# A change to a kernel

A Trainium2 kernel in Tile. Each change is traced through the code before it is run; then its result is given, and at the end why.

## The inputs

From the reference program:

~~~python
D_MODEL = 1024
BATCH = 1
SEQ = 256
DEPTH = 1
N_MIXERS = 3
N_MEM = 256
MIX_WIDTH = (3 * D_MODEL) // 4
XATTN_HEADS = 4
XATTN_WIDTH = D_MODEL - MIX_WIDTH
XATTN_HEAD_DIM = XATTN_WIDTH // XATTN_HEADS
CAT_WIDTH = MIX_WIDTH + XATTN_WIDTH
S5_GROUP = 16
S5_GROUPS = MIX_WIDTH // S5_GROUP
S5_STATE = 64
S5_DT_MIN = 1e-3
S5_DT_MAX = 1e-1
S5_IN = MIX_WIDTH
ML_HEADS = 4
ML_QK = MIX_WIDTH // 2
ML_DQK = ML_QK // ML_HEADS
ML_DV = MIX_WIDTH // ML_HEADS
ML_CONV = 4
ML_CHUNK = 64
ML_IN = 2 * ML_QK + 2 * MIX_WIDTH + 2 * ML_HEADS
RET_HEADS = 4
RET_QK = MIX_WIDTH // 2
RET_DQK = RET_QK // RET_HEADS
RET_DV = MIX_WIDTH // RET_HEADS
RET_CHUNK = 128
RET_IN = 2 * RET_QK + 2 * MIX_WIDTH
ROPE_BASE = 10000.0
N_EXPERTS = 32
TOP_K = 4
D_EXPERT = D_MODEL
SWIGLU_LIMIT = 7.0
SWIGLU_ALPHA = 1.702
MOE_BLOCK = 256
DEEPNORM_ALPHA = (2.0 * DEPTH) ** 0.25
DEEPNORM_BETA = (8.0 * DEPTH) ** -0.25
LN_EPS = 1e-5
kernel_name = 'hybrid_s5_mlstm_retention_moe_deepnorm'
~~~

The reference program's inputs, by name, type and shape:

~~~text
x: float32 [1, 256, 1024]
mem: float32 [1, 256, 1024]
positions: int32 [1, 256]
mem_w_k: float32 [1024, 256]
mem_w_v: float32 [1024, 256]
l0_w_in: float32 [1024, 1024]
l0_s5_a_re: float32 [48, 64]
l0_s5_a_im: float32 [48, 64]
l0_s5_log_dt: float32 [48]
l0_s5_b_re: float32 [48, 64, 16]
l0_s5_b_im: float32 [48, 64, 16]
l0_s5_c_re: float32 [48, 16, 64]
l0_s5_c_im: float32 [48, 16, 64]
l0_s5_d: float32 [768]
l0_s5_w_glu: float32 [768, 768]
l0_s5_b_glu: float32 [768]
l1_w_in: float32 [1024, 2568]
l1_ml_conv_q: float32 [4, 384]
l1_ml_conv_k: float32 [4, 384]
l1_ml_b_i: float32 [4]
l1_ml_b_f: float32 [4]
l1_ml_norm_g: float32 [768]
l2_w_in: float32 [1024, 2560]
l2_ret_norm_g: float32 [768]
l3_w_in: float32 [1024, 1024]
l3_s5_a_re: float32 [48, 64]
l3_s5_a_im: float32 [48, 64]
l3_s5_log_dt: float32 [48]
l3_s5_b_re: float32 [48, 64, 16]
l3_s5_b_im: float32 [48, 64, 16]
l3_s5_c_re: float32 [48, 16, 64]
l3_s5_c_im: float32 [48, 16, 64]
l3_s5_d: float32 [768]
l3_s5_w_glu: float32 [768, 768]
l3_s5_b_glu: float32 [768]
w_out: float32 [1, 1024, 1024]
ln1_g: float32 [1, 1024]
ln1_b: float32 [1, 1024]
ln2_g: float32 [1, 1024]
ln2_b: float32 [1, 1024]
router_w: float32 [1, 1024, 32]
router_b: float32 [1, 32]
exp_w_gu: float32 [1, 32, 1024, 2048]
exp_b_gu: float32 [1, 32, 2048]
exp_w_down: float32 [1, 32, 1024, 1024]
exp_b_down: float32 [1, 32, 1024]
~~~

## The kernel

This version passes the check below. Parts that the changes do not touch are left out, as marked.

~~~python
import math
from contextlib import ExitStack
import concourse.bass as bass
import concourse.tile as tile
from concourse import mybir
from concourse.masks import make_identity
from concourse._compat import with_exitstack
F32 = mybir.dt.float32
I32 = mybir.dt.int32
U32 = mybir.dt.uint32
AF = mybir.ActivationFunctionType
ALU = mybir.AluOpType
AX = mybir.AxisListType
P = 128
D = 1024
NT = 256
KT = D // P
MIX = 768
NG, NS, NH = 48, 64, 16
Q, NC = 8, 32
NE = 32
CAP = 64
ALPHA = 2.0 ** 0.25
LN_EPS = 1e-5
MISS = 8192.0
NBIG = 22
# ... lines 27 to 32 left out
RND = 12582912.0
# ... lines 34 to 64 left out
    dbg=lambda name, ap: None,
):
    nc = tc.nc
    V, S, PE, G, SP = nc.vector, nc.scalar, nc.tensor, nc.gpsimd, nc.sync
    keep = ctx.enter_context(tc.tile_pool(name="keep", bufs=1))
    big = ctx.enter_context(tc.tile_pool(name="big", bufs=NBIG))
    psum = ctx.enter_context(tc.tile_pool(name="psum", bufs=8, space=bass.MemoryType.PSUM))
    dram = ctx.enter_context(tc.tile_pool(name="dram", bufs=1, space=bass.MemoryType.DRAM))
    pre = ExitStack()
    prep = pre.enter_context(tc.tile_pool(name="pre", bufs=1))
    def big_tile(name):
        return big.tile([P, 2048], F32, tag="big", name=name)
    def bank(name):
        return psum.tile([P, 512], F32, tag="ps", name=name)
    def small(name, shape=(P, NG), dt=F32):
        return prep.tile(list(shape), dt, tag=name, name=name)
    def keep_t(name, shape, dt=F32):
        return keep.tile(list(shape), dt, tag=name, name=name)
    last_of = {}
    def pin(ins):
        key = (ins.ins.engine, id(nc.cur_bb.bb))
        if key in last_of:
            tc.add_manual_dep(
                ins.ins, last_of[key],
                mybir.DependencyInfo(mybir.DependencyClass.NoSync, mybir.DependencyReason.DATA), reason="order",
            )
        last_of[key] = ins.ins.name
        return ins
    class Ordered:
        def __init__(self, eng):
            self.eng = eng
        def __getattr__(self, name):
            f = getattr(self.eng, name)
            return f if name == "dma_start" else lambda *a, **k: pin(f(*a, **k))
    S = Ordered(S)
    V = Ordered(V)
    def mm(o, lhsT, rhs, start, stop, shared=False):
        pin(PE.matmul(o, lhsT, rhs, start=start, stop=stop, skip_group_check=shared))
    def tr(o, in_, idn=None):
        pin(PE.transpose(o, in_, ident if idn is None else idn))
    def tt(o, x0, x1, op, eng=None):
        return (eng or V).tensor_tensor(out=o, in0=x0, in1=x1, op=op)
    def ts(o, x0, s1, op0, s2=None, op1=ALU.bypass, eng=None):
        return (eng or V).tensor_scalar(out=o, in0=x0, scalar1=s1, scalar2=s2, op0=op0, op1=op1)
    def stt(o, x0, s, x1, op0, op1):
        return V.scalar_tensor_tensor(out=o, in0=x0, scalar=s, in1=x1, op0=op0, op1=op1)
    ones = keep_t("ones", (P, P))
    V.memset(ones, 1.0)
    ident = keep_t("ident", (P, P))
    make_identity(nc, ident)
    def busy(n):
        ps = bank("busy") if n else None
        for _ in range(n):
            mm(ps[:, 0:P], ones, ones, True, True)
# ... lines 119 to 128 left out
    x_sb = big_tile("x_sb").rearrange("p (i d) -> p i d", i=2)
# ... lines 130 to 164 left out
    for hf, eng in ((0, V.tensor_copy), (1, S.copy)):
# ... lines 166 to 184 left out
    dbg("@xT", None)
    def transposed(name, src):
        t = big_tile(name).rearrange("p (k n) -> p k n", k=KT)
        for i in range(2):
            for k4 in range(2):
                ps = bank(f"{name}{i}{k4}")
                for k in range(4):
                    kt = 4 * k4 + k
                    tr(ps[:, P * k : P * k + P], src[:, i, kt * P : (kt + 1) * P])
                S.copy(t[:, 4 * k4 : 4 * k4 + 4, i * P : (i + 1) * P], ps.rearrange("p (k n) -> p k n", k=4))
        return t
# ... lines 196 to 214 left out
    def together(*chains):
        chains = list(chains)
        while chains:
            chains = [c for c in chains if next(c, chains) is not chains]
    dt, mag, tmp = small("dt"), small("mag"), small("tmp")
    den, num, co_re, co_im = small("den"), small("num"), small("co_re"), small("co_im")
    def denominator():
        yield tt(den, lam_re, lam_re, ALU.mult)
        yield tt(tmp, lam_im, lam_im, ALU.mult)
        yield tt(den, den, tmp, ALU.add)
        yield V.reciprocal(den, den)
    together(dve_exp(dt, par[:, 2, :], "ea"), denominator())
    ang, kf, r1, r2, sgn = small("ang"), small("kf"), small("r1"), small("r2"), small("sgn")
    sn, cs, kh, dl = small("sn"), small("cs"), small("kh"), small("dl")
    def series(o, coef, last):
        yield ts(o, r2, coef[-1], ALU.mult)
        for ck in coef[-2:0:-1]:
            yield stt(o, o, ck, r2, ALU.add, ALU.mult)
        yield stt(o, o, coef[0], last, ALU.add, ALU.mult)
# ... lines 234 to 244 left out
        for _ in range(6):
# ... lines 246 to 252 left out
    def sign():
        for _ in range(3):
            yield
        yield ts(kh, kf, 0.5, ALU.mult, RND, ALU.add)
        yield ts(kh, kh, RND, ALU.subtract, -2.0, ALU.mult)
        yield tt(kh, kh, kf, ALU.add)
        yield tt(kh, kh, kh, ALU.mult)
        yield ts(sgn, kh, -2.0, ALU.mult, 1.0, ALU.add)
    def magnitude():
        yield tt(dl, dt, lam_re, ALU.mult)
        yield from dve_exp(mag, dl, "eb")
    together(angle(), sign(), magnitude())
    def cmul(o_re, o_im, x_re, x_im, y_re, y_im, t1, t2):
        tt(t1, x_re, y_re, ALU.mult)
        tt(t2, x_im, y_im, ALU.mult)
        tt(o_re, t1, t2, ALU.subtract)
        tt(t1, x_re, y_im, ALU.mult)
        tt(t2, x_im, y_re, ALU.mult)
        tt(o_im, t1, t2, ALU.add)
# ... lines 272 to 286 left out
    for n in (1, 2, 4):
        top = [apw[:, k, n : n + 1, :].to_broadcast([P, n, NG]) for k in range(2)]
        cmul(
            apw[:, 0, n + 1 : 2 * n + 1, :], apw[:, 1, n + 1 : 2 * n + 1, :],
            apw[:, 0, 1 : n + 1, :], apw[:, 1, 1 : n + 1, :], top[0], top[1], t1[:, 0:n, :], t2[:, 0:n, :],
        )
    tab = [bank("tab0")[:, 0 : (Q + 1) * NG], bank("tab1")[:, 0 : (Q + 1) * NG]]
    S.copy(tab[0], apw[:, 0].rearrange("p k g -> p (k g)"))
    S.mul(tab[1], apw[:, 1].rearrange("p k g -> p (k g)"), sga)
    tab = [t.rearrange("p (k g) -> p g k", g=NG) for t in tab]
    ca, cb = mats(
        "cab", lambda h: rawc[:, h].rearrange("g q p -> g (q p)"),
        lambda o, v: S.mul(o, v, sgc), lambda o, v, pq: S.mul(o, v, sgc[pq]),
    )
    ca_pad = pad[1]
    G.memset(ca_pad[:, 768:784], 0.0)
    bbt = big_tile("bbt")
    bba, bbb = (bbt[:, 768 * k : 768 * k + 768].rearrange("p (g h) -> p g h", h=NH) for k in range(2))
    tt(bba, ba, co_re.unsqueeze(2).to_broadcast([P, NG, NH]), ALU.mult)
    tt(ba, bb_, co_im.unsqueeze(2).to_broadcast([P, NG, NH]), ALU.mult)
    tt(bba, bba, ba, ALU.add)
    for q in range(2):
        S.copy(bbb[64 * q : 64 * q + 64], bba[64 - 64 * q : P - 64 * q])
    dbg("apw", apw)
    dbg("@M1A", None)
    ptmp = [big_tile(f"ptmp{k}") for k in range(2)]
    def power(name, j, k0, m):
        gs = slice(16 * j, 16 * j + 16)
        o = big_tile(name)
        for dst, mat, tb in ((o, m[0], tab[0]), (ptmp[j % 2], m[1], tab[1])):
            tt(
                dst.rearrange("p (g k h) -> p g k h", g=16, k=Q),
                mat[:, gs, :].unsqueeze(2).to_broadcast([P, 16, Q, NH]),
                tb[:, gs, k0 : k0 + Q].unsqueeze(3).to_broadcast([P, 16, Q, NH]), ALU.mult,
            )
        tt(o, o, ptmp[j % 2], ALU.add, G)
        return [o[:, P * g : P * g + P] for g in range(16)]
    m1p = sum((power(f"m1p{j}", j, 0, (bba, bbb)) for j in range(3)), [])
    dbg("@LD", None)
# ... lines 326 to 331 left out
    for kt in range(KT):
        for q in range(6):
            mm(
                ups[q // 2][:, NT * (q % 2) : NT * (q % 2) + NT], win[kt][:, P * q : P * q + P], xT[:, kt, :],
                kt == 0 and q % 2 == 0, kt == KT - 1, True,
            )
    ut = big_tile("ut")[:, 0:1536].rearrange("p (q s c) -> p q s c", q=6, s=Q)
    for b in range(3):
        S.copy(
            ut[:, 2 * b : 2 * b + 2].rearrange("p q s c -> p q c s"),
            ups[b].rearrange("p (q c s) -> p q c s", q=2, s=Q),
        )
    ud = dram.tile([MIX, NT], F32, tag="ud", name="ud")
# ... lines 345 to 354 left out
    def proj(name, o, lhs_of, rhs_of):
        ps = bank(name)
        for q in range(2):
            for kt in range(KT):
                mm(ps[:, NT * q : NT * q + NT], lhs_of(q, kt), rhs_of(q, kt), kt == 0, kt == KT - 1)
        S.copy(o, ps.rearrange("p (q n) -> p q n", q=2))
    proj("qps", xqT, lambda q, kt: win[kt][:, MIX + P * q : MIX + P * q + P], lambda q, kt: xT[:, kt, :])
    dbg("@M1B", None)
    m1t = []
    for j in range(3):
        t = big_tile(f"m1t{j}")
        for g4 in range(4):
            ps = bank(f"m1tp{j}{g4}")
            for n in range(4):
                tr(ps[:, P * n : P * n + P], m1p[16 * j + 4 * g4 + n])
            S.copy(t[:, 512 * g4 : 512 * g4 + 512], ps)
        m1t += [t[:, P * g : P * g + P] for g in range(16)]
    dbg("@W", None)
# ... lines 373 to 376 left out
    for a in range(2):
        pa = slice(64 * a, 64 * a + 64)
        for o, src in ((cv[pa, 0], cs), (cv[pa, 1], sn), (mv_[pa], mag)):
            G.tensor_copy(o, src[pa].rearrange("p (r a) -> p a r", a=2)[:, a])
    e_, f_ = small("e_", (P, 2, 24)), small("f_", (P, 2, 24))
    r8 = small("r8", (P, 24, NC))
# ... lines 383 to 388 left out
    def cmul4(o_re, o_im, x_re, x_im, y_re, y_im, t):
        yield tt(t[0], x_re, y_re, ALU.mult)
        yield tt(t[1], x_im, y_im, ALU.mult)
        yield tt(t[2], x_re, y_im, ALU.mult)
        yield tt(t[3], x_im, y_re, ALU.mult)
        yield tt(o_re, t[0], t[1], ALU.subtract)
        yield tt(o_im, t[2], t[3], ALU.add)
    def sq(o, i_):
        return cmul4(o[:, 0], o[:, 1], i_[:, 0], i_[:, 1], i_[:, 0], i_[:, 1], s4)
    for o, i_ in ((e_, cv), (f_, e_), (e_, f_)):
        together(sq(o, i_))
# ... lines 400 to 402 left out
    while n < NC:
        b_ = [cur[:, q].unsqueeze(2).to_broadcast([P, 24, n]) for q in range(2)]
        together(
            cmul4(
                wre[:, :, n : 2 * n], wim[:, :, n : 2 * n], wre[:, :, 0:n], wim[:, :, 0:n], b_[0], b_[1],
                [u[:, :, 0:n] for u in us],
            ),
            sq(nxt, cur) if 2 * n < NC else iter(()),
        )
        n, cur, nxt = 2 * n, nxt, cur
    for _ in range(3):
        tt(mv_, mv_, mv_, ALU.mult)
    G.tensor_copy(r8, mv_.unsqueeze(2).to_broadcast([P, 24, NC]))
    G.memset(r8[:, :, 0], 0.0)
    dbg("@K", None)
# ... lines 418 to 421 left out
    for b in range(3):
        ps = bank(f"kb{b}")
        for l in range(4):
            for j in range(4):
                g = 12 * j + 4 * b + l
                mm(
                    ps[32 * j : 32 * j + 32, P * l : P * l + P], ca_pad[:, NH * g : NH * g + 2 * NH], m1p[g],
                    l == 0, True, True,
                )
        S.copy(kr[:, b, :], ps)
    for b in range(3):
        ps = bank(f"kc{b}")
        for l in range(4):
            tr(ps[:, P * l : P * l + P], kr[:, b, P * l : P * l + P])
        S.copy(
            k_sb.rearrange("p (j l) h -> p l j h", j=4)[:, 4 * b : 4 * b + 4],
            ps.rearrange("p (l j h) -> p l j h", l=4, j=4)[:, :, :, 0:NH],
# ... lines 439 to 441 left out
    kd = dram.tile([48, row], F32, tag="kd", name="kd")
    SP.dma_start(kd[:, 0 : 7 * 256].rearrange("r (k n) -> r k n", k=7), zt.unsqueeze(1).to_broadcast([48, 7, 256]))
    tj = []
    for j in range(3):
# ... lines 446 to 453 left out
        SP.dma_start(t, bass.AP(tensor=kj.tensor, offset=kj.offset, ap=[[256, Q], [row, NH], [1, 2048]]))
# ... lines 455 to 458 left out
    dbg("@KM", None)
    proj("kps", kT, lambda q, kt: wk[:, kt, P * q : P * q + P], lambda q, kt: memT[:, kt, :])
    wr = keep_t("wr", (P, KT, NE))
    SP.dma_start(wr, router_w[0].rearrange("(k p) n -> p k n", p=P))
    bgu = keep_t("bgu", (2 * NE, D))
    for b in range(2):
        SP.dma_start(bgu[NE * b : NE * b + NE, :], b_gu[0, :, D * b : D * b + D])
    dbg("@SM", None)
    scores = []
    for i in range(2):
        sc = [bank(f"sc{i}{e}") for e in range(2)]
        for h2 in range(2):
            for e in range(2):
                pe = slice(64 * e, 64 * e + 64)
                mm(
                    sc[e][:, NT * h2 : NT * h2 + NT], xqT[pe, h2, i * P : (i + 1) * P], kT[pe, h2, :],
                    True, True, True,
                )
        scores.append(sc)
    dbg("@SIN", None)
    s_in = big_tile("s_in")[:, 0:1536].rearrange("p (l n) -> p l n", l=6)
    for r2 in range(3):
        ps = bank(f"sip{r2}")
        for rr in range(2):
            for a in range(2):
                for j in range(4):
                    gl = 2 * (2 * r2 + rr) + a
                    mm(
                        ps[32 * j : 32 * j + 32, 256 * rr : 256 * rr + 256]
                        .rearrange("p (q a s) -> p a q s", q=2, a=2)[:, a],
                        u_sb[:, 12 * j + gl, :], m1t[12 * j + gl].rearrange("p (q s) -> p q s", q=2),
                        rr == 0 and a == 0, True, True,
                    )
        S.copy(s_in[:, 2 * r2 : 2 * r2 + 2, :], ps.rearrange("p (l n) -> p l n", l=2))
    svt = big_tile("sv")
    sv = [svt[:, 768 * q : 768 * q + 768] for q in range(2)]
    for q in range(2):
        dst = sv[q].rearrange("p (j l c) -> p l j c", j=4, l=6)
        for l0, l1 in ((0, 4), (4, 6)):
            ps = bank(f"stp{q}{l0}")
            for n in range(l1 - l0):
                tr(ps[:, P * n : P * n + P], s_in[:, l0 + n, P * q : P * q + P])
            S.copy(dst[:, l0:l1], ps[:, 0 : P * (l1 - l0)].rearrange("p (l j c) -> p l j c", j=4, c=NC))
    dbg("@M2A", None)
    m2 = sum((power(f"m2{j}", j, 1, (ca, cb)) for j in range(3)), [])
    dbg("@SMb", None)
    prob = big_tile("prob").rearrange("p (i h m) -> p i h m", i=2, h=4)
    for i, sc in enumerate(scores):
        mx, sm = small(f"mx{i}", (P, 4)), small(f"sm{i}", (P, 4))
        for e in range(2):
# ... lines 509 to 513 left out
        for hd in range(4):
            S.activation(
                prob[:, i, hd, :], sc[hd % 2][:, NT * (hd // 2) : NT * (hd // 2) + NT], AF.Exp,
                bias=mx[:, hd : hd + 1], scale=0.125, accum_out=sm[:, hd : hd + 1],
            )
        V.reciprocal(sm, sm)
# ... lines 520 to 527 left out
    r8f = r8.rearrange("p r c -> p (r c)")
    for o, x0, x1, op in ((g_re, s_re, s_im, ALU.add), (g_im, s_im, s_re, ALU.subtract)):
        tt(ta, x0, w_re, ALU.mult)
        tt(tb, x1, w_im, ALU.mult)
        tt(ta, ta, tb, op)
        V.tensor_tensor_scan(out=o, data0=r8f, data1=ta, initial=0.0, op0=ALU.mult, op1=ALU.add)
# ... lines 534 to 536 left out
    def load_wo(k2):
        t = big_tile(f"wo{k2}").rearrange("p (k n) -> p k n", k=2)
        if k2 == 3:
            SP.dma_start(t, w_out[0, MIX:D, :].rearrange("(k p) n -> p k n", p=P))
        elif k2 < 2:
            SP.dma_start(t, ov[0:P, 2 * k2 : 2 * k2 + 2, :])
        else:
            op = ov[P:192].rearrange("r (q e) n -> e r q n", e=2)
            for e in range(2):
                SP.dma_start(t[64 * e : 64 * e + 64], op[e])
        return [t[:, 0, :], t[:, 1, :]]
    wo += load_wo(3)
    dbg("@SC2", None)
# ... lines 550 to 552 left out
    def most(t):
        return t.rearrange("p (r c) -> p r c", c=NC)[:, :, 0 : NC - 1]
    for q, y0, y1, op in ((0, w_re, w_im, ALU.subtract), (1, w_im, w_re, ALU.add)):
        tt(most(ta), most(g_re), most(y0), ALU.mult)
        tt(most(tb), most(g_im), most(y1), ALU.mult)
        for a in range(2):
            pa = slice(64 * a, 64 * a + 64)
            tt(xv[64 * q : 64 * q + 64, a, :, 1:NC], most(ta)[pa], most(tb)[pa], op)
    dbg("@VM", None)
    proj("vmp", vm, lambda q, kt: memT[:, kt, P * q : P * q + P], lambda q, kt: wv[:, kt, :])
    dbg("@LGL", None)
    wgl = []
    gv = w_glu.rearrange("(j r) n -> r j n", r=192)
    for k2 in range(3):
        t = big_tile(f"wgl{k2}")[:, 0:1536].rearrange("p (k n) -> p k n", k=2)
        if k2 < 2:
            SP.dma_start(t, gv[0:P, 2 * k2 : 2 * k2 + 2, :])
        else:
            gp = gv[P:192].rearrange("r (q e) n -> e r q n", e=2)
            for e in range(2):
# ... lines 573 to 577 left out
    for i in range(2):
        for m in range(2):
            ps = bank(f"pTp{i}{m}")
            for hd in range(4):
                tr(ps[:, P * hd : P * hd + P], prob[:, i, hd, m * P : (m + 1) * P])
            S.copy(pT[:, m, :, i * P : (i + 1) * P], ps.rearrange("p (h n) -> p h n", h=4))
    pv = bank("pv")
    for h2 in range(2):
        for m in range(2):
            for e in range(2):
                hd = 2 * h2 + e
                mm(
                    pv[64 * e : 64 * e + 64, NT * h2 : NT * h2 + NT], vm[:, m, 64 * hd : 64 * hd + 64],
                    pT[:, m, hd, :], m == 0 and h2 == 0, m == 1, True,
                )
    S.copy(ymem, pv.rearrange("p (q n) -> p q n", q=2))
    for k2 in range(3):
        wo += load_wo(k2)
# ... lines 596 to 598 left out
    def out_mem(i):
        for hf in range(2):
            for q in range(2):
                mm(yp[i][hf], cat[q][:, i * P : (i + 1) * P], wo[q][:, 512 * hf : 512 * hf + 512], q == 0, False)
    out_mem(1)
    dbg("@Yt", None)
    yb = [bank(f"yb{b}") for b in range(3)]
    def y_out(gl, j):
        return yb[gl // 4][32 * j : 32 * j + 32, P * (gl % 4) : P * (gl % 4) + P]
    for gl in range(12):
        for j in range(4):
            mm(
                y_out(gl, j).rearrange("p (t h) -> p t h", h=NH), u_sb[:, 12 * j + gl, :], tj[12 * j + gl],
                gl % 4 == 0, False, True,
            )
    dbg("@Yx", None)
    for gl in range(12):
        for j in range(4):
            mm(
                y_out(gl, j), xs[:, 12 * j + gl, :], m2[12 * j + gl],
                False, True, True,
            )
    dbg("@GEL", None)
# ... lines 622 to 633 left out
    for t4 in range(2):
        ts_ = slice(4 * t4, 4 * t4 + 4)
        ps = bank(f"yTa{t4}")
        for t in range(4):
            tr(ps[:, P * t : P * t + P], yg[:, 4 * t4 + t, 0:8, :].rearrange("p g h -> p (g h)"))
        (S.copy if t4 else V.tensor_copy)(yT_v[:, ts_, 0:4, :], ps.rearrange("p (t q c) -> p t q c", t=4, q=4))
    for t4 in range(2):
        ts_ = slice(4 * t4, 4 * t4 + 4)
        ps = bank(f"yTb{t4}")
        for t in range(4):
            tr(ps[0:64, P * t : P * t + P], yg[:, 4 * t4 + t, 8:12, :].rearrange("p g h -> p (g h)"))
        for e, eng in ((0, V.tensor_copy), (1, S.copy)):
            eng(
                yT_v[64 * e : 64 * e + 64, ts_, 4:6, :],
                ps[0:64, :].rearrange("p (t q e c) -> p e t q c", t=4, q=2, e=2)[:, e],
            )
    bgp = bank("bgp")
    tr(bgp[:, 0:6], bg6, ident[0:6, 0:6])
    bglu = small("bglu", (P, 6))
    V.tensor_copy(bglu, bgp[:, 0:6])
    tr(bgp[:, 8:24], gl16, ident[0:16, 0:16])
    gcol, wg, rb2 = small("gcol", (P, 16)), keep_t("wg", (P, KT, NE)), keep_t("rb2", (1, NE))
    V.tensor_copy(gcol, bgp[:, 8:24])
    tt(wg, wr, gcol[:, 0:KT].unsqueeze(2).to_broadcast([P, KT, NE]), ALU.mult, G)
    rbp = bank("rbp")
    for kt in range(KT):
        mm(rbp[0:1, 0:NE], gcol[:, KT + kt : KT + kt + 1], wr[:, kt, :], kt == 0, False)
    mm(rbp[0:1, 0:NE], ones[0:1, 0:1], rb, False, True)
    V.tensor_copy(rb2, rbp[0:1, 0:NE])
    ymT = big_tile("ymT")[:, 0:1536].rearrange("p (q n) -> p q n", q=6)
    for mq in range(6):
        ps = bank(f"zp{mq}")
        for kq in range(6):
            if mq < 4:
                mm(ps[:, 0:NT], wgl[kq][:, 192 * mq : 192 * mq + P], yT[:, kq, :], kq == 0, kq == 5)
                continue
            for e in range(2):
                c0 = 192 * (2 * (mq - 4) + e) + P
                mm(ps[64 * e : 64 * e + 64, 0:NT], wgl[kq][:, c0 : c0 + 64], yT[:, kq, :], kq == 0, kq == 5, True)
        S.activation(sgm[:, mq % 2, :], ps[:, 0:NT], AF.Sigmoid, bias=bglu[:, mq : mq + 1], scale=1.0)
        tt(ymT[:, mq, :], yT[:, mq, :], sgm[:, mq % 2, :], ALU.mult)
    dbg("ymT", ymT)
    dbg("@OUT", None)
    x_sb = big_tile("x2").rearrange("p (i d) -> p i d", i=2)
    for i in (1, 0):
        SP.dma_start(x_sb[:, i, :], x[0, i * P : (i + 1) * P, :])
    gb = big_tile("gb").rearrange("p (r n) -> p r n", r=2)
    def spread(o, src):
        for r in range(2):
            for hf in range(2):
                ps = bank(f"{o.name}{r}{hf}")
                mm(ps, ident[0:2, r : r + 1].to_broadcast([2, P]), src[:, 512 * hf : 512 * hf + 512], True, True)
                S.copy(o[:, r, 512 * hf : 512 * hf + 512], ps)
    for r, src in enumerate((ln1_g, ln1_b)):
        SP.dma_start(gb[:, r, :], src.rearrange("o n -> (o n)").partition_broadcast(P))
    def norm_stats(pre_, hf, n):
        st = keep_t(f"st{n}", (P, 2, 6)) if hf == 0 else norm_of[n]
        norm_of[n] = st
        V.bn_stats(st[:, hf, :], pre_[:, 512 * hf : 512 * hf + 512])
    norm_of = {}
    def norm_of_stats(n):
        mv = keep_t(f"mv{n}", (P, 2))
        ve, yv, tv_ = (keep_t(f"{k}{n}", (P, 1)) for k in ("ve", "yv", "tv"))
        sh = keep_t(f"sh{n}", (P, 1), I32)
        V.bn_aggr(mv, norm_of[n])
        ts(ve, mv[:, 1:2], LN_EPS, ALU.add)
        ts(sh, ve.bitcast(I32), 1, ALU.arith_shift_right)
        ts(yv.bitcast(I32), sh, -1.0, ALU.mult, float(0x5F3759DF), ALU.add)
        f = 1.0
        for _ in range(3):
            stt(tv_, yv, ve, yv, ALU.mult, ALU.mult)
            stt(yv, tv_, 3.0 * f * f, yv, ALU.subtract, ALU.mult)
            f = -2.0 * f**3
        ts(yv, yv, 1.0 / f, ALU.mult)
        return mv[:, 0:1], yv
    iota_i, iota_j = small("iota_i", (P, CAP), I32), small("iota_j", (P, NE), I32)
    iota64 = keep_t("iota64", (P, CAP))
    G.iota(iota_i, pattern=[[1, CAP]], base=-int(MISS), channel_multiplier=0)
    G.tensor_copy(iota64, iota_i)
    iota32 = keep_t("iota32", (P, NE))
    G.iota(iota_j, pattern=[[1, NE]], base=0, channel_multiplier=0)
    G.tensor_copy(iota32, iota_j)
    lower = keep_t("lower", (P, P))
    G.affine_select(
        out=lower, in_=ones, compare_op=ALU.is_gt, fill=0.0, base=0, pattern=[[1, P]], channel_multiplier=-1
    )
    h_sb = big_tile("h_sb").rearrange("p (i d) -> p i d", i=2)
    def affine(i, hf, eng):
        hs = slice(512 * hf, 512 * hf + 512)
        tt(h_sb[:, i, hs], x_sb[:, i, hs], gb[:, 0, hs], ALU.mult, eng)
        tt(h_sb[:, i, hs], h_sb[:, i, hs], gb[:, 1, hs], ALU.add, eng)
    cat += [ymT[:, q, :] for q in range(6)]
    for i in range(2):
        for hf in range(2):
            hs = slice(512 * hf, 512 * hf + 512)
            for q in range(2, 8):
                mm(yp[i][hf], cat[q][:, i * P : (i + 1) * P], wo[q][:, hs], False, q == 7)
            stt(x_sb[:, i, hs], x_sb[:, i, hs], ALPHA, yp[i][hf], ALU.mult, ALU.add)
            norm_stats(x_sb[:, i, :], hf, f"a{i}")
        mean, rs = norm_of_stats(f"a{i}")
        for hf in range(2):
            hs = slice(512 * hf, 512 * hf + 512)
            ts(x_sb[:, i, hs], x_sb[:, i, hs], mean, ALU.subtract, rs, ALU.mult)
        affine(i, 0, G)
        if i == 0:
            affine(i, 1, G)
    bdt = big_tile("bd")
    bd = bdt[0:NE, 0:D]
    SP.dma_start(bd, b_down[0])
    dbg("@router", None)
    hT = big_tile("hT").rearrange("p (k n) -> p k n", k=KT)
    lg, m8, ix = keep_t("lg", (P, 2, NE)), keep_t("m8", (P, 2, 8)), keep_t("ix", (P, 2, 8), U32)
    ixf, ex, sm2 = keep_t("ixf", (P, 2, 4)), keep_t("ex", (P, 2, 4)), keep_t("sm2", (P, 2))
    oh4, og4 = (bdt[:, D + NT * k : D + NT * k + NT].rearrange("p (i k e) -> p i k e", i=2, e=NE) for k in (1, 2))
    msk, gate, rk = (keep_t(n, (P, 2, NE)) for n in ("msk", "gate", "rk"))
    def logits(i):
        for k4 in range(2):
            ps = bank(f"hTp{i}{k4}")
            for k in range(4):
                kt = 4 * k4 + k
                tr(ps[:, P * k : P * k + P], x_sb[:, i, kt * P : (kt + 1) * P])
            S.copy(hT[:, 4 * k4 : 4 * k4 + 4, i * P : (i + 1) * P], ps.rearrange("p (k n) -> p k n", k=4))
        ps = bank(f"lgp{i}")
        mm(ps[0:NE, 0:P], rb2, ones[0:1, :], True, False)
        for kt in range(KT):
            mm(ps[0:NE, 0:P], wg[:, kt, :], hT[:, kt, i * P : (i + 1) * P], False, kt == KT - 1)
        lgt = bdt[0:NE, D + 768 + P * i : D + 768 + P * i + P]
        S.copy(lgt, ps[0:NE, 0:P])
        return lgt
    def logits_t(i, lgt):
        ps = bank(f"lgq{i}")
        tr(ps[:, 0:NE], lgt, ident[0:NE, 0:NE])
        return ps[:, 0:NE]
    def chosen(i, lgp):
        V.tensor_copy(lg[:, i, :], lgp)
        V.max(out=m8[:, i, :], in_=lg[:, i, :])
        V.max_index(out=ix[:, i, :], in_max=m8[:, i, :], in_values=lg[:, i, :])
        V.tensor_copy(ixf[:, i, :], ix[:, i, 0:4])
        tt(
            oh4[:, i], iota32.unsqueeze(1).to_broadcast([P, 4, NE]), ixf[:, i].unsqueeze(2).to_broadcast([P, 4, NE]),
            ALU.is_equal,
        )
        V.tensor_reduce(out=msk[:, i, :], in_=oh4[:, i].rearrange("p k e -> p e k"), axis=AX.X, op=ALU.add)
    def ranks(i, ps):
        stt(rk[:, i, :], msk[:, i, :], -MISS, ps, ALU.mult, ALU.add)
    def up_bias(n, sel):
        ps = [bank(f"gu{b}_{n}") for b in range(2)]
        for hf in range(2):
            for b in range(2):
                mm(
                    ps[b][64 * hf : 64 * hf + 64, :], sel[b],
                    bgu[NE * b : NE * b + NE, 512 * hf : 512 * hf + 512], True, False, True,
                )
        return ps
    def sel_of(e):
        return [ident[NE * b : NE * b + NE, NE * b + e : NE * b + e + 1].to_broadcast([NE, CAP]) for b in range(2)]
    lg0 = logits(0)
    ps = up_bias("e0", sel_of(0))
# ... lines 792 to 795 left out
    rkp0, rkp1 = bank("rkp0"), bank("rkp1")
    mm(rkp0[:, 0:NE], lower, msk[:, 0, :], True, True)
    ranks(0, rkp0[:, 0:NE])
    busy(2)
    lg1 = logits_t(1, lg1)
    mm(rkp1[:, 0:NE], ones, msk[:, 0, :], True, False, True)
    dbg("@experts", None)
    acc = big_tile("acc").rearrange("p (i d) -> p i d", i=2)
    def acc_init():
        ps = bank("gTp")
        for i in range(2):
            tr(ps[0:NE, P * i : P * i + P], gate[:, i, :])
        gT = bdt[0:NE, D : D + 2 * P].rearrange("p (i t) -> p i t", i=2)
        S.copy(gT, ps[0:NE, 0:NT].rearrange("p (i n) -> p i n", i=2))
        for i in range(2):
            for hf in range(2):
                ps = bank(f"aip{i}{hf}")
                mm(ps, gT[:, i, :], bd[:, 512 * hf : 512 * hf + 512], True, True)
                V.scalar_tensor_tensor(
                    out=acc[:, i, 512 * hf : 512 * hf + 512], in0=h_sb[:, i, 512 * hf : 512 * hf + 512],
                    scalar=ALPHA, in1=ps, op0=ALU.mult, op1=ALU.add,
                )
    pre.close()
    work = ctx.enter_context(tc.tile_pool(name="work", bufs=2))
    def wt(shape, tag, name, dt=F32):
        n = 2 if tag in ("ogT", "y") else 1
        return work.tile(list(shape), dt, tag=tag, name=f"{tag}_{name}", bufs=n)
    def gather(n, rank, base, between=lambda: None):
        oh = wt((P, 2, CAP), "oh", n)
        ps = bank(f"xgp_{n}")
        for i in range(2):
            if i:
                between()
            ts(oh[:, i, :], base, rank[i], ALU.is_equal)
            for kt in range(KT):
                mm(
                    ps[:, CAP * kt : CAP * kt + CAP], h_sb[:, i, kt * P : (kt + 1) * P], oh[:, i, :],
                    kt == 0 and i == 0, i == 1, True,
                )
        xg = wt((P, KT, CAP), "xg", n)
        S.copy(xg, ps.rearrange("p (k c) -> p k c", k=KT))
        return xg
    def slot_gates(og, rank, gt, base):
        for i in range(2):
            ts(og[:, i, :], base, rank[i], ALU.is_equal, gt[i], ALU.mult)
    def gates_t(n, og, k):
        ps = bank(f"ogp_{n}")
        for i in range(2):
            tr(ps[0:k, P * i : P * i + P], og[:, i, 0:k])
        ogT = wt((P, 2, P), "ogT", n)
        S.copy(ogT[0:k], ps[0:k, 0:NT].rearrange("p (i t) -> p i t", i=2))
        return ogT
    def up(ps, xg, w_of):
        for kt in range(KT):
            w = w_of(kt)
            for b in range(2):
                for hf in range(2):
                    mm(
                        ps[b][64 * hf : 64 * hf + 64, :], xg[:, kt, :],
                        w[:, D * b + 512 * hf : D * b + 512 * hf + 512], False, kt == KT - 1, True,
                    )
    def act(n, ps):
        xl_, xr = wt((P, 512), "xl", n), wt((P, 512), "xr", n)
        sg = wt((P, 512), "sg", n)
        V.tensor_scalar(out=xl_, in0=ps[0], scalar1=7.0, scalar2=None, op0=ALU.min)
        S.activation(sg, xl_, AF.Sigmoid, scale=1.702)
        V.tensor_scalar(out=xr, in0=ps[1], scalar1=7.0, scalar2=-7.0, op0=ALU.min, op1=ALU.max)
        V.scalar_tensor_tensor(out=xr, in0=xr, scalar=1.0, in1=xl_, op0=ALU.add, op1=ALU.mult)
        V.tensor_tensor(out=xr, in0=xr, in1=sg, op=ALU.mult)
        return xr
    def act_t(n, a):
        ps = bank(f"atp_{n}")
        for c in range(4):
            tr(ps[:, P * c : P * c + P], a[:, P * c : P * c + P])
        at = wt((P, 512), "xl", f"t{n}")
        S.copy(at, ps)
        at = at.rearrange("p (c s) -> p c s", c=4)
        return at
    def down(n, at, w_of, y):
        ps = bank(f"dn_{n}")
        for kk in range(KT):
            w = w_of(kk)
            for dh in range(2):
                mm(
                    ps[64 * dh : 64 * dh + 64, :], at[:, kk % 4, 64 * (kk // 4) : 64 * (kk // 4) + 64],
                    w[:, 512 * dh : 512 * dh + 512], kk == 0, kk == KT - 1, True,
                )
        for dh, eng in ((0, V.tensor_copy), (1, S.copy)):
            eng(y[:, 512 * dh : 512 * dh + 512], ps[64 * dh : 64 * dh + 64, :])
    def combine(n, y, ogT, done=lambda i, dh: None):
        for i in range(2):
            for dh in range(2):
                ps = bank(f"cb{i}{dh}_{n}")
                ds_ = slice(512 * dh, 512 * dh + 512)
                mm(ps, ogT[:, i, :], y[:, ds_], True, True)
                last_of["acc"] = tt(acc[:, i, ds_], acc[:, i, ds_], ps, ALU.add).ins.name
                done(i, dh)
    def load_gu(n, src, kt):
        t = big_tile(f"gu{kt}_{n}")
        SP.dma_start(t, src[kt * P : (kt + 1) * P, :])
        return t
    def load_down(n, src, k2):
        t = big_tile(f"dn{k2}_{n}").rearrange("p (k n) -> p k n", k=2)
        SP.dma_start(t, src[2 * k2 * P : (2 * k2 + 2) * P, :].rearrange("(k p) n -> p k n", p=P))
        return [t[:, 0, :], t[:, 1, :]]
    def gather_of(e, *between):
        return gather(f"e{e}", [rk[:, i, e : e + 1] for i in range(2)], iota64, *between)
    def slot_gates_of(e):
        slot_gates(
            og[:, :, CAP * (e % 2) : CAP * (e % 2) + CAP], [rk[:, i, e : e + 1] for i in range(2)],
            [gate[:, i, e : e + 1] for i in range(2)], iota64,
        )
    def rest_of_ranks():
        chosen(1, lg1)
        busy(0)
        mm(rkp1[:, 0:NE], lower, msk[:, 1, :], False, True, True)
        ranks(1, rkp1[:, 0:NE])
        busy(3)
    xg = gather_of(0, rest_of_ranks)
    V = nc.vector
    for i in range(2):
        tt(ex[:, i, :], m8[:, i, 0:4], m8[:, i, 0:1].to_broadcast([P, 4]), ALU.subtract)
        S.activation(ex[:, i, :], ex[:, i, :], AF.Exp, accum_out=sm2[:, i : i + 1])
    V.reciprocal(sm2, sm2)
    tt(ex, ex, sm2.unsqueeze(2).to_broadcast([P, 2, 4]), ALU.mult)
    tt(og4, oh4, ex.unsqueeze(3).to_broadcast([P, 2, 4, NE]), ALU.mult)
    for i in range(2):
        V.tensor_reduce(out=gate[:, i, :], in_=og4[:, i].rearrange("p k e -> p e k"), axis=AX.X, op=ALU.add)
    og = wt((P, 2, 2 * CAP), "og", "e0")
    slot_gates_of(0)
    cnt_f = keep_t("cnt_f", (1, 1))
    dbg("rk", rk)
    dbg("gate", gate)
    y = last = None
    for e in range(NE):
        gu = [load_gu(f"e{e}", w_gu[0, e], kt) for kt in range(KT)]
        dn = []
        for k2 in range(4):
            dn += load_down(f"e{e}", w_down[0, e], k2)
        if e == NE - 1:
            cnt = wt((1, 1), "cnt", "cnt", I32)
            tc.add_manual_dep(
                V.tensor_copy(cnt, cnt_f).ins, last_of["acc"],
                mybir.DependencyInfo(mybir.DependencyClass.NoSync, mybir.DependencyReason.DATA), reason="order",
            )
            fullest = nc.values_load(cnt, min_val=0, max_val=NT)
        up(ps, xg, lambda kt: gu[kt])
        if e == 0:
            for i in range(2):
                mm(rkp0[0:1, NE : 2 * NE], ones[:, 0:1], msk[:, i, :], i == 0, i == 1, True)
            V.tensor_reduce(out=cnt_f, in_=rkp0[0:1, NE : 2 * NE], axis=AX.X, op=ALU.max)
            acc_init()
        a = act(f"e{e}", ps)
        if e % 2 == 0:
            y = wt((P, D), "y", f"e{e}")
        if last is not None:
            combine(*last)
            last = None
        if e + 1 < NE:
            if e % 2:
                ogT = gates_t(f"e{e}", og, P)
                og = wt((P, 2, 2 * CAP), "og", f"e{e + 1}")
            xg = gather_of(e + 1)
            slot_gates_of(e + 1)
        elif e % 2:
            ogT = gates_t(f"e{e}", og, P)
        at = act_t(f"e{e}", a)
        if e + 1 < NE:
            ps = up_bias(f"e{e + 1}", sel_of(e + 1))
        down(f"e{e}", at, lambda kk: dn[kk], y[64 * (e % 2) : 64 * (e % 2) + 64, :])
        if e % 2:
            last = (f"e{e}", y, ogT)
    combine(*last)
    with tc.If(fullest > CAP):
        ecur, pidx = keep_t("ecur", (P, 1)), keep_t("pidx", (P, 1))
        pidx_i, tidx = keep_t("pidx_i", (P, 1), I32), keep_t("tidx", (P, 1), I32)
        G.iota(pidx_i, pattern=[[0, 1]], base=0, channel_multiplier=1)
        V.tensor_scalar(out=tidx, in0=pidx_i, scalar1=31, scalar2=None, op0=ALU.bitwise_and)
        V.tensor_copy(pidx, tidx)
        V.memset(ecur, 0.0)
        with tc.For_i(0, NE, 1) as e:
            eoh, esel = wt((P, NE), "eoh", "f"), wt((P, 1), "esel", "f")
            V.tensor_scalar(out=eoh, in0=iota32, scalar1=ecur, scalar2=None, op0=ALU.is_equal)
            V.tensor_tensor(out=esel, in0=pidx, in1=ecur, op=ALU.is_equal)
            er, eg, et = wt((P, 2), "er", "f"), wt((P, 2), "eg", "f"), wt((P, 2, NE), "et", "f")
            eb = eoh.unsqueeze(1).to_broadcast([P, 2, NE])
            V.tensor_tensor(out=et, in0=rk, in1=eb, op=ALU.mult)
            V.tensor_reduce(out=er, in_=et, axis=AX.X, op=ALU.add)
            V.tensor_tensor(out=et, in0=gate, in1=eb, op=ALU.mult)
            V.tensor_reduce(out=eg, in_=et, axis=AX.X, op=ALU.add)
            sel = [esel[NE * b : NE * b + NE, :].to_broadcast([NE, CAP]) for b in range(2)]
            for rnd in range(1, NT // CAP):
                base = wt((P, CAP), "base", f"b{rnd}")
                ts(base, iota64, float(CAP * rnd), ALU.add)
                og = wt((P, 2, 2 * CAP), "og", f"f{rnd}")
                erank = [er[:, i : i + 1] for i in range(2)]
                xg = gather(f"f{rnd}", erank, base)
                slot_gates(og[:, :, 0:CAP], erank, [eg[:, i : i + 1] for i in range(2)], base)
                ogT = gates_t(f"f{rnd}", og, CAP)
                gsrc = w_gu[0, bass.ds(e, 1)].rearrange("o k n -> (o k) n")
                dsrc = w_down[0, bass.ds(e, 1)].rearrange("o k n -> (o k) n")
                ps = up_bias(f"f{rnd}", sel)
                up(ps, xg, lambda kt: load_gu(f"f{rnd}", gsrc, kt))
                a = act(f"f{rnd}", ps)
                dn = []
                for k2 in range(4):
                    dn += load_down(f"f{rnd}", dsrc, k2)
                y = wt((P, D), "y", f"f{rnd}")
                down(f"f{rnd}", act_t(f"f{rnd}", a), lambda kk: dn[kk], y[0:CAP, :])
                combine(f"f{rnd}", y[0:CAP, :], ogT[0:CAP])
            V.tensor_scalar(out=ecur, in0=ecur, scalar1=1.0, scalar2=None, op0=ALU.add)
    dbg("@ln2", None)
    rows2 = big_tile("rows2")[0:2, 0:D]
    for r, src in enumerate((ln2_g, ln2_b)):
        SP.dma_start(rows2[r : r + 1, :], src)
    gb2 = big_tile("gb2").rearrange("p (r n) -> p r n", r=2)
    spread(gb2, rows2)
    for i in range(2):
        o = big_tile(f"o{i}")[:, 0:D]
        for hf in range(2):
            norm_stats(acc[:, i, :], hf, f"b{i}")
        mean, rs = norm_of_stats(f"b{i}")
        for hf in range(2):
            hs = slice(512 * hf, 512 * hf + 512)
            stt(acc[:, i, hs], acc[:, i, hs], mean, gb2[:, 0, hs], ALU.subtract, ALU.mult)
            stt(o[:, hs], acc[:, i, hs], rs, gb2[:, 1, hs], ALU.mult, ALU.add)
            (SP if hf else S).dma_start(out[0, i * P : (i + 1) * P, hs], o[:, hs])
_INS = [
    'x', 'mem', 'mem_w_k', 'mem_w_v', 'l0_w_in', 'l0_s5_a_re', 'l0_s5_a_im', 'l0_s5_log_dt', 'l0_s5_b_re',
    'l0_s5_b_im', 'l0_s5_c_re', 'l0_s5_c_im', 'l0_s5_d', 'l0_s5_w_glu', 'l0_s5_b_glu', 'w_out', 'ln1_g', 'ln1_b',
    'ln2_g', 'ln2_b', 'router_w', 'router_b', 'exp_w_gu', 'exp_b_gu', 'exp_w_down', 'exp_b_down',
]
_OUTS = [((1, 256, 1024), 'float32')]
def kernel(**inputs):
    import numpy as _np
    import concourse.bacc as _bacc
    import concourse.tile as _tile
    from concourse import mybir as _mybir
    from concourse.bass_utils import run_bass_kernel_spmd as _run
    nc = _bacc.Bacc("TRN2", target_bir_lowering=False, num_devices=1)
    arrays, args = {}, []
    for name in _INS:
        a = _np.ascontiguousarray(inputs[name])
        arrays[f"in_{name}_dram"] = a
        args.append(nc.dram_tensor(f"in_{name}_dram", a.shape, _mybir.dt.from_np(a.dtype), kind="ExternalInput").ap())
    for i, (shape, dtype) in enumerate(_OUTS):
        dt = _mybir.dt.from_np(_np.dtype(dtype))
        args.append(nc.dram_tensor(f"out_{i}_dram", shape, dt, kind="ExternalOutput").ap())
    with _tile.TileContext(nc) as tc:
        kernel_body(tc, *args)
    r = _run(nc, [arrays], core_ids=[0])
    got = tuple(r.results[0][f"out_{i}_dram"] for i in range(len(_OUTS)))
    return got[0]
~~~

## The check

Each version is built for the chip and then run in the instruction-level simulator with its race detector on. The run must end, and the outputs must be finite and agree with the reference within bounds. A version can fail by a data race, a semaphore race, a deadlock, NaN or inf, wrong values, a read of memory that it has not written, or a refusal by the build. The simulator fills memory that was never written with NaN and refuses most reads of bytes that still belong to an earlier tile. Tile gives a tile its slot at its first write; tiles of one tag take their slots in the order in which the code first writes them, while other ready work may be reordered; a deadlock over slots is found when the kernel is built.

## Change 1, to the kernel above

~~~diff
--- before.py
+++ after.py
@@ -678,18 +678,12 @@
     for i in (1, 0):
         SP.dma_start(x_sb[:, i, :], x[0, i * P : (i + 1) * P, :])
     gb = big_tile("gb").rearrange("p (r n) -> p r n", r=2)
-    def spread(o, src):
-        for r in range(2):
-            for hf in range(2):
-                ps = bank(f"{o.name}{r}{hf}")
-                mm(ps, ident[0:2, r : r + 1].to_broadcast([2, P]), src[:, 512 * hf : 512 * hf + 512], True, True)
-                S.copy(o[:, r, 512 * hf : 512 * hf + 512], ps)
     for r, src in enumerate((ln1_g, ln1_b)):
         SP.dma_start(gb[:, r, :], src.rearrange("o n -> (o n)").partition_broadcast(P))
-    def norm_stats(pre_, hf, n):
+    def norm_stats(half, hf, n):
         st = keep_t(f"st{n}", (P, 2, 6)) if hf == 0 else norm_of[n]
         norm_of[n] = st
-        V.bn_stats(st[:, hf, :], pre_[:, 512 * hf : 512 * hf + 512])
+        V.bn_stats(st[:, hf, :], half)
     norm_of = {}
     def norm_of_stats(n):
         mv = keep_t(f"mv{n}", (P, 2))
@@ -729,8 +723,8 @@
             for q in range(2, 8):
                 mm(yp[i][hf], cat[q][:, i * P : (i + 1) * P], wo[q][:, hs], False, q == 7)
             stt(x_sb[:, i, hs], x_sb[:, i, hs], ALPHA, yp[i][hf], ALU.mult, ALU.add)
-            norm_stats(x_sb[:, i, :], hf, f"a{i}")
-        mean, rs = norm_of_stats(f"a{i}")
+            norm_stats(x_sb[:, i, hs], hf, f"{i}")
+        mean, rs = norm_of_stats(f"{i}")
         for hf in range(2):
             hs = slice(512 * hf, 512 * hf + 512)
             ts(x_sb[:, i, hs], x_sb[:, i, hs], mean, ALU.subtract, rs, ALU.mult)
@@ -907,7 +901,6 @@
         )
     def rest_of_ranks():
         chosen(1, lg1)
-        busy(0)
         mm(rkp1[:, 0:NE], lower, msk[:, 1, :], False, True, True)
         ranks(1, rkp1[:, 0:NE])
         busy(3)
@@ -926,8 +919,34 @@
     cnt_f = keep_t("cnt_f", (1, 1))
     dbg("rk", rk)
     dbg("gate", gate)
+    def finish(n, src, early):
+        for i in range(2):
+            for hf in range(2):
+                early(i, hf)
+                norm_stats(src[i][hf], hf, f"{i}")
+            mean, rs = norm_of_stats(f"{i}")
+            nb = keep_t(f"nb{i}", (P, 1))
+            stt(nb, mean, -1.0, rs, ALU.mult, ALU.mult)
+            for hf in (1, 0):
+                hs = slice(512 * hf, 512 * hf + 512)
+                oh = o[:, i, hs]
+                if hf:
+                    S.activation(oh, src[i][hf], AF.Identity, bias=nb, scale=rs)
+                    tt(oh, oh, gb2[:, 0, hs], ALU.mult, G)
+                    tt(oh, oh, gb2[:, 1, hs], ALU.add, V if i else G)
+                else:
+                    stt(oh, src[i][hf], mean, gb2[:, 0, hs], ALU.subtract, ALU.mult)
+                    stt(oh, oh, rs, gb2[:, 1, hs], ALU.mult, ALU.add)
+            for hf in range(2):
+                hs = slice(512 * hf, 512 * hf + 512)
+                (SP if hf else S).dma_start(out[0, i * P : (i + 1) * P, hs], o[:, i, hs])
     y = last = None
     for e in range(NE):
+        if e == NE - 2:
+            rows2 = big_tile("rows2")[0:2, 0:D]
+            for r, src in enumerate((ln2_g, ln2_b)):
+                SP.dma_start(rows2[r : r + 1, :], src)
+            gb2 = big_tile("gb2").rearrange("p (r n) -> p r n", r=2)
         gu = [load_gu(f"e{e}", w_gu[0, e], kt) for kt in range(KT)]
         dn = []
         for k2 in range(4):
@@ -945,6 +964,18 @@
                 mm(rkp0[0:1, NE : 2 * NE], ones[:, 0:1], msk[:, i, :], i == 0, i == 1, True)
             V.tensor_reduce(out=cnt_f, in_=rkp0[0:1, NE : 2 * NE], axis=AX.X, op=ALU.max)
             acc_init()
+        if e == NE - 2:
+            for r in range(2):
+                for hf in range(2):
+                    hs = slice(512 * hf, 512 * hf + 512)
+                    bc = bank(f"bc{r}{hf}")
+                    mm(bc, ident[0:2, r : r + 1].to_broadcast([2, P]), rows2[:, hs], True, True)
+                    S.copy(gb2[:, r, hs], bc)
+        if e == NE - 1:
+            accp = [[bank(f"accp{i}{hf}") for hf in range(2)] for i in range(2)]
+            for i in range(2):
+                for hf in range(2):
+                    mm(accp[i][hf], ident, acc[:, i, 512 * hf : 512 * hf + 512], True, False)
         a = act(f"e{e}", ps)
         if e % 2 == 0:
             y = wt((P, D), "y", f"e{e}")
@@ -965,7 +996,15 @@
         down(f"e{e}", at, lambda kk: dn[kk], y[64 * (e % 2) : 64 * (e % 2) + 64, :])
         if e % 2:
             last = (f"e{e}", y, ogT)
-    combine(*last)
+    _, y, ogT = last
+    o = big_tile("o").rearrange("p (i d) -> p i d", i=2)
+    finish(
+        "e", accp,
+        lambda i, hf: mm(accp[i][hf], ogT[:, i, :], y[:, 512 * hf : 512 * hf + 512], False, True),
+    )
+    for i in range(2):
+        for hf in range(2):
+            S.copy(acc[:, i, 512 * hf : 512 * hf + 512], accp[i][hf])
     with tc.If(fullest > CAP):
         ecur, pidx = keep_t("ecur", (P, 1)), keep_t("pidx", (P, 1))
         pidx_i, tidx = keep_t("pidx_i", (P, 1), I32), keep_t("tidx", (P, 1), I32)
@@ -1004,22 +1043,10 @@
                 down(f"f{rnd}", act_t(f"f{rnd}", a), lambda kk: dn[kk], y[0:CAP, :])
                 combine(f"f{rnd}", y[0:CAP, :], ogT[0:CAP])
             V.tensor_scalar(out=ecur, in0=ecur, scalar1=1.0, scalar2=None, op0=ALU.add)
-    dbg("@ln2", None)
-    rows2 = big_tile("rows2")[0:2, 0:D]
-    for r, src in enumerate((ln2_g, ln2_b)):
-        SP.dma_start(rows2[r : r + 1, :], src)
-    gb2 = big_tile("gb2").rearrange("p (r n) -> p r n", r=2)
-    spread(gb2, rows2)
-    for i in range(2):
-        o = big_tile(f"o{i}")[:, 0:D]
-        for hf in range(2):
-            norm_stats(acc[:, i, :], hf, f"b{i}")
-        mean, rs = norm_of_stats(f"b{i}")
-        for hf in range(2):
-            hs = slice(512 * hf, 512 * hf + 512)
-            stt(acc[:, i, hs], acc[:, i, hs], mean, gb2[:, 0, hs], ALU.subtract, ALU.mult)
-            stt(o[:, hs], acc[:, i, hs], rs, gb2[:, 1, hs], ALU.mult, ALU.add)
-            (SP if hf else S).dma_start(out[0, i * P : (i + 1) * P, hs], o[:, hs])
+    with tc.If(fullest > CAP):
+        finish(
+            "f", [[acc[:, i, 512 * hf : 512 * hf + 512] for hf in range(2)] for i in range(2)], lambda i, hf: None
+        )
 _INS = [
     'x', 'mem', 'mem_w_k', 'mem_w_v', 'l0_w_in', 'l0_s5_a_re', 'l0_s5_a_im', 'l0_s5_log_dt', 'l0_s5_b_re',
     'l0_s5_b_im', 'l0_s5_c_re', 'l0_s5_c_im', 'l0_s5_d', 'l0_s5_w_glu', 'l0_s5_b_glu', 'w_out', 'ln1_g', 'ln1_b',
~~~

### Trace

1. The hunks in order.
- a. `spread` is removed. `norm_stats` now takes the 512-column half directly.
- b. LN1 passes `x_sb[:, i, hs]`. The statistic tags change from `a{i}` to `{i}` (`st0`, `mv0`, `ve0`, ... in pool `keep`, bufs=1).
- c. `busy(0)` is removed.
- d. New `finish`: statistics under tags `{i}`, new `nb{i}`, writes to `o`, reads of `gb2`, DMAs to `out`.
- e. At e=30, `rows2` is loaded and `gb2` is declared (tag `big`, 22 slots).
- f. At e=30, four `bc` banks fill `gb2`. At e=31, four `accp` banks (tag `ps`, 8 slots) get `acc` through an identity matmul with start=True, stop=False.
- g. The final `combine(*last)` becomes matmuls into `accp` inside `finish("e")`, followed by `S.copy` of `accp` into `acc`.
- h. The old LN2 tail is replaced by a second `tc.If(fullest > CAP)` running `finish("f")` on `acc`.

2. Hunks a to c. `x_sb[:, i, hs]` is the same 512 columns as `pre_[:, 512*hf : 512*hf+512]`. `busy(0)` allocates no bank (`if n else None`) and its loop runs zero times, so no instruction and no wait go with it. `spread` had one caller, in the removed tail.

3. Can the shared tags `st0`, `mv0`, `yv0` block? Each tag has one slot. The LN1 tiles are last read by `ts(x_sb, x_sb, mean, ..., rs)`, long before `finish("e")` writes the next tile of that tag. `finish("e")` ends its reads before the second If. The "f" tiles are written and read wholly inside that If. Each tile is released before its successor is first written.

4. The state of `last` through the loop. It is set by `if e % 2: last = (...)` and consumed by `if last is not None: combine(*last)`.
- e=0: `acc_init()` writes `acc`; `last` is None.
- e=1: `last` = pair (0,1).
- e=2: combine(e1) after `act`, then `last = None`.
- e=15: `last` = pair (14,15), combined at e=16.
- e=29: `last` = pair (28,29).
- e=30: combine(e29), then None.
- e=31: `last` is None, so no combine. At the end `last` = pair (30,31).

5. Does the snapshot `mm(accp[i][hf], ident, acc[...], True, False)` miss a combine? It is traced at e=31, after combine(e29) at e=30, so `acc` holds the residual, the `b_down` term and experts 0 to 29. Tile orders this read after the `tt(acc, acc, ps)` writes. With lhsT `ident` [128,128] and rhs [128,512], the output is [128,512] fp32, exactly one bank. The missing pair (30,31) comes from `early(i, hf)`: `mm(accp[i][hf], ogT[:, i, :], y[:, ...], False, True)`, with the operands of the old combine. `y` rows 0:64 come from e=30 and rows 64:128 from e=31. The sum is complete.

6. Do the written-bits survive between the two matmuls? The Trainium skill, "PSUM — Partial Sum Buffer", states that `first_mm` clears bits only over the bank holding its output, and warns about a second group opening in the same bank. The start=True matmuls in between target `ogp`, `atp` and `dn`, which are separate live tiles in other banks. The identity matmul sets the bits on all 128 partitions and 512 columns, so the second matmul adds.

7. PSUM slots at e=31.
- Held on entry: `gu0_e31`, `gu1_e31` (2).
- `accp` adds 4, total 6. `dn_e30` may still hold a slot until its V and S copies finish; those need no new bank.
- `act` frees the two `gu` banks, leaving 4.
- `ogp_e31`, `atp_e31` and `dn_e31` bring the count to at most 7. No `up_bias` or gather runs at e=31.
- `rkp0` was last read at e=0, `rkp1` and `lg1` before the loop.
- The count stays at or below 8, and the `S.copy(acc, accp)` lines release `accp` before the first If.

At e=30, `gu` takes 2 and `bc` up to 4. Each `bc` is freed by its own `S.copy`.

8. PE order. `pin` places the `accp` matmuls after `up(e31)` and before `gates_t`. They wait on V's combine(e29), whose matmuls come earlier on PE. The `bc` matmuls wait on the `rows2` DMA and sit between `up(e30)` and combine(e29); `rows2` is traced ahead of the `gu` e30 loads. On S, the `bc` copies precede the sigmoid of `act(e30)` and depend only on PE work traced earlier. No cycle forms.

9. Slots of `big`. `x2`, `gb`, `bd` and `hT` have no reader after e=0. The resident tiles are `h_sb` and `acc`, both also read in the If.
- e=30: `h_sb`, `acc`, `rows2`, 8 `gu`, 4 `dn` = 15. `gb2` makes 16.
- Could later loads take all 22 slots before `gb2` gets one? Tiles of one tag are first written in code order. `gb2`'s first write, `S.copy(gb2[:, r, hs], bc)`, is traced before the `gu` e31 loads, so it is served first.
- e=31: `h_sb`, `acc`, `gb2`, 12 weights = 15. `o` makes 16.
- Fallback loop: `h_sb`, `acc`, `gb2` and `o` hold 4, leaving 18. Each `gu` tile is freed after its four matmuls, and `dn` needs 4.

10. First writers. `rows2` rows 0 and 1 come from two DMAs, and the matmul reads partitions 0:2 only. `gb2` has all four (r, hf) quarters written at e=30. `o[:, i, hs]` is first written by the activation (hf=1) or the first `stt` (hf=0), before any read. `nb` is written before the activation. The closure names `o` and `gb2` are bound before `finish` is called.

11. Values and operand legality in `finish("e")`.
- hf=1: `rs*src + nb` with `nb = mean * -1 * rs` gives `(src - mean)*rs`. It is then multiplied by gain and the bias is added.
- hf=0: `(src - mean)*g`, then `*rs + b`. The result is the same.
- GpSimd touches only `oh` and `gb2`, both in SBUF, so the ban on GpSimd in PSUM is respected.
- `stt(oh, src, mean, gb2, ...)` has one PSUM tensor input, the limit for VectorE.
- `bn_stats` reads 512 fp32 from PSUM on VectorE, which may read PSUM.
- All SBUF inputs start at partition 0.
- ScalarE reads `accp[i][1]` and VectorE's `stt` reads `accp[i][0]`, different banks. The same-bank pairs (`bn_stats` against the activation, `stt` against `S.copy`) are two engines on one tile, which Tile serializes.
- The two consecutive G ops for i=0 are elementwise on the same partitions, so no core reads another core's rows.

12. The double write of `out`. When `fullest <= 64`, only "e" writes it, with complete sums. Otherwise the first If adds overflow tokens to `acc`, refreshed from `accp`, and "f" rewrites `out`. Is the rewrite ordered after the first DMA? Each "f" DMA of (i, hs) reads `o[:, i, hs]` after it is rewritten, and that rewrite must wait for the "e" DMA reading the same bytes to complete. Both DMAs to one `out` region are chained through `o`. `fullest` now feeds two Ifs; its register is not rewritten in between.

13. Removed tail. Its waits concerned, among others, `acc`, `gb2` and `o{i}`, whose reads reappear in `finish` on tracked tiles. `last_of["acc"]` is read at e=31, where it still names combine(e29).

14. Weighing. No certain fault appears. The riskiest new access is the accumulation group held open in `accp` across `act`, `gates_t`, `act_t` and `down`. It is opened by `mm(accp[i][hf], ident, acc[...], True, False)` following the last combine at e=30, closed by the matmul of `early(i, hf)`, and covered by a peak of at most 8 banks. The remaining risk is the build's handling of one-slot tags reused inside the second If. The forecast is a pass.

Verdict before the run: it passes the check (chance of passing: 70 in 100).

### Result

The version deadlocked.

~~~text
DeadlockException: Deadlock detected!
Tile gu0_f1_5733 (needed by I-5663, BassTileConditionalBlock from kernel.py::1008) is waiting for a slot of tag 'big' of pool 'big' (bufs=22); only 4 of that tag's slots are held (by acc_1386, gb2_5333, h_sb_1225, o_5598), but this control-flow block can't start until as many are free as its body uses.
If the tiles on a line above must be live at the same time, raise bufs= for their tag or give some of them another tag.
  line 1071, in kernel: with _tile.TileContext(nc) as tc:
~~~

## Trying a fix

The message says that the conditional at line 1008, the first `tc.If(fullest > CAP)`, needs a slot of `big` for `gu0_f1`, with four of 22 held: `h_sb`, `acc`, `gb2`, `o`. Its body loads 12 weight tiles in each of three rounds, and enough slots must be free before it starts. The old version held only `h_sb` and `acc` there, leaving 20; now 18 remain, so the body likely counts 19 or 20. The change set this off: `finish("f", ...)` after the block reads `gb2` and rewrites `o`, keeping both alive across it. A repair can end both lives before the block. Raising NBIG costs 8 KiB per partition per slot. Using `acc` for output and reloading `gb2` needs none, and keeps the two writes of `out` chained.

~~~diff
--- before.py
+++ after.py
@@ -930,5 +930,5 @@
             for hf in (1, 0):
                 hs = slice(512 * hf, 512 * hf + 512)
-                oh = o[:, i, hs]
+                oh = acc[:, i, hs]
                 if hf:
                     S.activation(oh, src[i][hf], AF.Identity, bias=nb, scale=rs)
@@ -940,5 +940,5 @@
             for hf in range(2):
                 hs = slice(512 * hf, 512 * hf + 512)
-                (SP if hf else S).dma_start(out[0, i * P : (i + 1) * P, hs], o[:, i, hs])
+                (SP if hf else S).dma_start(out[0, i * P : (i + 1) * P, hs], acc[:, i, hs])
     y = last = None
     for e in range(NE):
@@ -998,5 +998,4 @@
             last = (f"e{e}", y, ogT)
     _, y, ogT = last
-    o = big_tile("o").rearrange("p (i d) -> p i d", i=2)
     finish(
         "e", accp,
@@ -1045,4 +1044,7 @@
             V.tensor_scalar(out=ecur, in0=ecur, scalar1=1.0, scalar2=None, op0=ALU.add)
     with tc.If(fullest > CAP):
+        gb2 = big_tile("gb3").rearrange("p (r n) -> p r n", r=2)
+        for r, src in enumerate((ln2_g, ln2_b)):
+            SP.dma_start(gb2[:, r, :], src.rearrange("o n -> (o n)").partition_broadcast(P))
         finish(
             "f", [[acc[:, i, 512 * hf : 512 * hf + 512] for hf in range(2)] for i in range(2)], lambda i, hf: None
~~~

Only `h_sb` and `acc` now cross the first If, as in the passing kernel, so 20 slots are free. `finish("e")` overwrites `acc` after the snapshot matmuls read it; the copies from `accp` restore the sums once the output DMAs have read it. The second If takes one `big` tile, and in place each half is read before it is overwritten. The remaining risk is a hidden second limit, on one-slot `keep` tags or on PSUM, at either If. Chance of passing: 82 in 100.

The patched version passed the check.

The run confirms that with `gb2` and `o` no longer live across the first If the build completes; the patched version was not run on a chip. It does not fix the body's demand at 19 or 20. The patch cures the fault for the check and keeps the early finish. It adds an order: `S.copy(acc, ...)` must now wait for the output DMAs that read `acc`. No run tested either hunk group alone.

## Why change 1 failed

The deciding rule comes from the message: a control-flow block cannot start until enough slots of a tag are free, counted at its entry for its whole body; it does not wait for them tile by tile. A tile whose last reader has to run behind the block, as those in `finish("f")` do here, cannot give its slot back in time.

Before the change the order of the code protected the block: the removed tail created `gb2` and `o{i}` only after the If.

On a chip. The build stops while the instructions are being ordered, so no program exists and nothing reaches a chip.

The trace in hindsight. Step 9 counted correctly and closed wrongly: "`h_sb`, `acc`, `gb2` and `o` hold 4, leaving 18. Each `gu` tile is freed after its four matmuls, and `dn` needs 4." It assumed that a conditional block takes slots as straight-line code does, and compared 18 with the live minimum. It never compared 18 with the slots free at the same If before the change.

Step 13 passed over the evidence, since it looked at the reads of the removed tail and not at where its tiles were created. Step 14 placed the remaining risk on one-slot tags in the second If, which the message does not name and the patched version still uses there.

Step 12 orders the two writes of `out` through the shared `o`, one of the two tiles at fault. The patched version keeps that chain through `acc`: its refresh from `accp` waits for the first DMAs. No run shown says that the second If was taken. No run showed a second fault.

To carry over. When a change makes a tile live across a control-flow block, such as a `tc.If`, whose body allocates from the same tag, count that tag's free slots at block entry before and after the change. Treat a drop as a possible build deadlock even when the body's live minimum still fits.
